# A change to a kernel

A Trainium2 kernel in Tile. Each change is traced through the code before it is run; then its result is given, and at the end why.

## The inputs

From the reference program:

~~~python
D_MODEL = 2048
BATCH = 1
SEQ = 512
DEPTH = 1
CHUNK = 64
N_META = 16
Q_BLOCK = 128
N_BRANCH = 2
BRANCH_WIDTH = D_MODEL // 2
HD_A = 128
H_A = BRANCH_WIDTH // HD_A
KV_A = H_A // 2
ROT_A = HD_A // 4
H_IDX = D_MODEL // 128
D_IDX = 64
ROT_IDX = D_IDX // 4
TOPK_MAX = 256
DK_B = 128
H_B = BRANCH_WIDTH // DK_B
DV_B = BRANCH_WIDTH // H_B
ROPE_THETA = 500000.0
EPS = 1e-6
SPLIT_SIZES = (H_A * HD_A, KV_A * HD_A, KV_A * HD_A, BRANCH_WIDTH,
               H_IDX * D_IDX, D_IDX, H_IDX,
               H_B * DK_B, H_B * DK_B, H_B * DV_B, BRANCH_WIDTH,
               N_BRANCH * D_MODEL)
N_IN = sum(SPLIT_SIZES)
kernel_name = "hybrid_dsa_hgrn2_gated_merge"
_drawn_inputs = setup_inputs
def setup_inputs(seed: int = 0) -> dict:
    key = jax.random.key(seed)
    ks = jax.random.split(key, 12)
    f32 = jnp.float32
    D = D_MODEL
    return {
        "x": jax.random.normal(ks[0], (BATCH, SEQ, D), f32),
        "meta_tokens": jax.random.normal(ks[1], (N_META, D), f32),
        "hgrn_lb_logits": 0.1 * jax.random.normal(ks[2], (DEPTH + 1, H_B * DK_B), f32),
        "norm_g": 1.0 + 0.02 * jax.random.normal(ks[3], (DEPTH, D), f32),
        "w_in": jax.random.normal(ks[4], (DEPTH, D, N_IN), f32) * D ** -0.5,
        "q_norm_g": 1.0 + 0.02 * jax.random.normal(ks[5], (DEPTH, HD_A), f32),
        "k_norm_g": 1.0 + 0.02 * jax.random.normal(ks[6], (DEPTH, HD_A), f32),
        "idx_k_norm_g": 1.0 + 0.02 * jax.random.normal(ks[7], (DEPTH, D_IDX), f32),
        "hgrn_out_norm_g": 1.0 + 0.02 * jax.random.normal(ks[8], (DEPTH, DV_B), f32),
        "w_branch": jax.random.normal(ks[9], (DEPTH, N_BRANCH, BRANCH_WIDTH, D), f32) * BRANCH_WIDTH ** -0.5,
        "w_out": jax.random.normal(ks[10], (DEPTH, D, D), f32) * D ** -0.5,
    }
def setup_inputs(seed=0):
    import zlib
    import numpy as np
    out = dict(_drawn_inputs(seed))
    spreads = {}
    factors = {'meta_tokens': 2.792,
     'hgrn_lb_logits': 8.0,
     'norm_g': 5.187,
     'q_norm_g': 8.0,
     'k_norm_g': 8.0,
     'idx_k_norm_g': 8.0,
     'hgrn_out_norm_g': 8.0}
    for name, (base, spread) in spreads.items():
        noise = np.random.default_rng([zlib.crc32(name.encode()), seed]).standard_normal(out[name].shape)
        drawn = base * np.exp(spread * noise) if base else spread * noise
        out[name] = __import__('jax').numpy.asarray(drawn.astype(out[name].dtype))
    for name, factor in factors.items():
        out[name] = (out[name] * factor).astype(out[name].dtype)
    return out
~~~

## The kernel

This version passes the check below. Parts that the changes do not touch are left out, as marked.

~~~python
from contextlib import ExitStack
import numpy as np
import concourse.bass as bass
import concourse.tile as tile
from concourse import mybir
from concourse._compat import with_exitstack
F32 = mybir.dt.float32
F32R = mybir.dt.float32r
BF16 = mybir.dt.bfloat16
U8 = mybir.dt.uint8
AF = mybir.ActivationFunctionType
OP = mybir.AluOpType
# ... lines 13 to 27 left out
WAIT = object()
# ... lines 29 to 33 left out
LAT = 180.0
# ... lines 35 to 39 left out
HA, HB, HC, HD = 0, 1, 2, 3
# ... lines 41 to 44 left out
class Core:
    def __init__(self, nc):
        self.nc = nc
        self.clk = {"pe": 0.0, "act": 0.0, "dve": 0.0, "pool": 0.0}
        self.wr = {}
        self.ac = {}
# ... lines 51 to 62 left out
        self.clk[eng] = e
# ... lines 64 to 88 left out
    def tr(self, out, in_, ident):
        self.nc.tensor.transpose(out, in_, ident)
        return self.at("pe", 107.0, [out], [in_])
    def act(self, out, in_, f, **kw):
        self.nc.scalar.activation(out, in_, f, **kw)
        outs = [out] + ([kw["accum_out"]] if "accum_out" in kw else [])
        ins = [in_] + [v for v in kw.values() if not isinstance(v, (int, float)) and v is not kw.get("accum_out")]
        c = 190 if "accum_out" in kw and self.more["act"] else 0
        return self.at("act", 60 + 0.833 * self.n(in_) + c, outs, ins)
    def tt(self, out, a, b, op):
        self.nc.vector.tensor_tensor(out, a, b, op=op)
        return self.at("dve", 65 + 1.042 * self.n(out), [out], [a, b])
# ... lines 101 to 127 left out
class Slots:
    def __init__(self, core, pool, tags, shape, space):
        self.core, self.pool, self.shape = core, pool, shape
        self.free = list(tags)
# ... lines 132 to 137 left out
    def get(self, name, dt=F32, home=None):
        assert self.free, "out of " + name
        now = self.core.clk["pe"]
        res = lambda x: int(x[1:]) % 4
        def key(x):
# ... lines 143 to 145 left out
            if home is None:
                return (wait, self.order.index(res(x)), self.last[x][0])
            return (wait + (0.0 if res(x) == home else 1500.0), self.last[x][0])
        t = min(self.free, key=key)
        self.free.remove(t)
        self.peak = max(self.peak, self.total - len(self.free))
        self.k += 1
        a = self.pool.tile(self.shape, dt, name=f"{name}_{self.k}", tag=t)
        nm = a.tensor.name
        self.tag[nm] = t
        self.core.ac[nm] = self.last[t]
        return a
    def put(self, *aps, late=0.0):
        for a in aps:
            nm = a.tensor.name
            t = self.tag.pop(nm)
# ... lines 162 to 167 stand in the diff
        for t in tags:
            self.last[t] = (self.core.clk["pe"], "pe")
@with_exitstack
def hybrid_kernel(ctx, tc, x, meta, vecs, w_in, rows, w_branch, w_out,
                  ident_d, tab_q, tab_a, tab_i, masks_d, out):
# ... lines 173 to 175 left out
    wp = ctx.enter_context(tc.tile_pool(name="weights", bufs=1))
    sp = ctx.enter_context(tc.tile_pool(name="slots", bufs=1))
    cp = ctx.enter_context(tc.tile_pool(name="consts", bufs=1))
    pp = ctx.enter_context(tc.tile_pool(name="psum", bufs=1, space=bass.MemoryType.PSUM))
    E = Core(nc)
    S = Slots(E, sp, [f"s{i}" for i in range(NSLOT)], [128, T], None)
    for i in range(NSLOT):
        sp.tile([128, T], F32, name=f"home{i}", tag=f"s{i}")
    B1 = Slots(E, pp, [f"b{i}" for i in range(6)], [128, 512], None)
    B2 = Slots(E, pp, ["c0"], [128, 2, 512], None)
    tasks, hold = [], []
    class Task:
        def __init__(self, gen, prio):
            self.gen, self.prio, self.t, self.done = gen, prio, 0.0, False
        def step(self):
# ... lines 191 to 196 left out
            if r is WAIT:
# ... lines 198 to 200 left out
    def spawn(gen, prio=1):
        t = Task(gen, prio)
        i = len(tasks)
        while i and tasks[i - 1].prio > prio:
            i -= 1
        tasks.insert(i, t)
        return t
    def pump(limit=3000.0):
        moved = True
        while moved:
            moved = False
            for t in list(tasks):
                now = E.clk["pe"]
                if t.prio > 5 and hold:
                    continue
                lim = limit if t.prio < 5 else 1200.0
                if t.t + MARGIN <= now and E.clk["dve"] < now + lim and E.clk["act"] < now + limit:
                    if not t.done and t.step():
                        moved = True
                        break
    def finish(t):
        while not t.done:
            pump(1e9)
# ... lines 224 to 228 left out
            else:
                assert any(u.step() for u in list(tasks)), "stuck"
    need = [2]
    def bank(name, ready=False):
        while len(B1.free) <= need[0] or ready and min(B1.last[t][0] for t in B1.free) > E.clk["pe"]:
            yield WAIT
        return B1.get(name)
    def pair(name, keep=0):
        while len(B2.free) <= keep:
            yield WAIT
        return B2.get(name)
    def ready():
        return sum(S.last[t][0] <= E.clk["pe"] for t in S.free)
    def slots(name, n=1, dt=F32, home=None):
        return [S.get(name, dt, home) for _ in range(n)]
    def slot(name, dt=F32, home=None):
        return S.get(name, dt, home)
    def lead(home, byte, turn=False):
        return (64 * home + byte + (DPO if turn else -DIST)) % 256 // 4
    X = {}
    blocks = [("m", NM, 0)] + [(b, 128, NM + 128 * b) for b in range(4)]
    def load_x(b, q):
        X[b] = slots("x", 4)
# ... lines 252 to 264 left out
    for c in range(2):
        s = wp.tile([128, 1088], F32, name=f"xm{c}", tag=f"wh{c}")[:, :1024]
        nc.sync.dma_start(s[:NM, :], meta[:, 1024 * c:1024 * c + 1024])
# ... lines 268 to 285 stand in the diff
        yield E.clk["pe"] + 3000.0
        for li, m in enumerate(LEVELS):
# ... lines 288 to 295 left out
    class Job:
        def __init__(self, kind, c0, nc_, meta=False, mv=None, kts=KT, done=None, req=None, n=0, pre=None):
            self.kind, self.c0, self.ncols, self.meta, self.kts = kind, c0, nc_, meta, kts
            self.done, self.req, self.n, self.pre = done, req, n, pre
# ... lines 300 to 302 left out
            for k0 in range(0, kts, step):
                ch = {"job": self, "k0": k0, "nk": step, "c0": c0, "ncols": nc_, "i": len(stream)}
                stream.append(ch)
                self.chunks.append(ch)
                ch["prep"] = len(preps_)
                preps_.append(ch)
    class Pair:
        def __init__(self, kind, c0, c1, k0, k1, nk, ncols, n=0, w=256, f=AF.Copy, done=None):
            self.kind, self.c0, self.n, self.done, self.nk, self.ncols = kind, c0, n, done, nk, ncols
            self.w, self.f = w, f
            self.meta, self.pre, self.req = False, None, None
            self.raw = {}
            for nm, c, k in (("11", c0, k0), ("21", c1, k0), ("22", c1, k1), ("12", c0, k1)):
                ch = self.raw[nm] = {"job": self, "k0": k, "nk": nk, "c0": c, "ncols": ncols, "i": len(stream)}
                stream.append(ch)
            self.ops = []
            for nm in ("11", "s2", "12", "s3", "s1", "22", "s4"):
                op = {"pair": self, "name": nm, "prep": len(preps_)}
                preps_.append(op)
                self.ops.append(op)
# ... lines 323 to 326 left out
    def load_chunk(ch):
        j, i = ch["job"], ch["i"]
# ... lines 329 to 394 left out
    def sum_1(pr):
        if not hasattr(pr, "s1"):
            load_upto(pr.raw["22"]["i"])
            pr.s1 = wp.tile([128, 1024], F32, name=f"sum1_{pr.raw['11']['i']}", tag="s1")
            E.tt(pr.s1, pr.raw["21"]["raw"], pr.raw["22"]["raw"], OP.add)
    def sum_2(pr):
        if not hasattr(pr, "s2"):
            pr.s2 = wp.tile([128, 1024], F32, name=f"sum2_{pr.raw['11']['i']}", tag="s2")
            E.tt(pr.s2, pr.s1, pr.raw["11"]["raw"], OP.add)
    def sum_3(pr):
        if not hasattr(pr, "s3"):
            pr.s3 = pr.raw["21"]["raw"]
            E.dma_add(pr.s3, pr.raw["11"]["raw"])
    def sum_4(pr):
        if not hasattr(pr, "s4"):
            pr.s4 = pr.raw["12"]["raw"]
            E.dma_add(pr.s4, pr.s2)
    def prep_op(k, op):
        pr, nm = op["pair"], op["name"]
        first = pr.raw["11"]["i"]
        load_upto(first + (0 if nm == "11" else 2 if nm == "s2" else 3))
        raw = {c: ch["raw"] for c, ch in pr.raw.items() if "raw" in ch}
        if nm in raw:
            src = raw[nm]
        else:
            for f in (sum_1, sum_2, sum_3, sum_4)[:int(nm[1]) if nm != "s1" else 1]:
                f(pr)
            src = {"s1": pr.s1, "s2": pr.s2, "s3": raw["21"], "s4": raw["12"]}[nm]
        home, half = HOME[nm]
        if pr.kind == "out":
            h, l = hi_lo(k, src, 1024, lead(0, MRES[MOP[nm]], True))
        else:
            h, l = hi_lo(k, src, 1024, lead(home, 1056 * half + 4 * (264 - pr.w)), 0 * (nm == "22"))
        w = pr.ncols
        op["h"], op["l"] = cut([h], w), cut(l, w)
        used = {"s3": 2, "22": 3, "s4": 4}.get(nm)
# ... lines 431 to 436 left out
    def turn_done():
        turned[0] -= 1
# ... lines 439 to 445 stand in the diff
        E.tt(lbt[:, :, 2], l1, lbt[:, :, 0], OP.subtract)
        yield E.act(lbt[:, :, 1:3], lbt[:, :, 1:3], AF.Exp)
# ... lines 448 to 453 left out
        turns["slots"] = slots("turns", 2)
        for n, o, nb, t in (("q", 64, 4, turns["slots"][0]), ("k", 128, 5, turns["slots"][1])):
            t = turns[n] = t[:, :64 * nb].rearrange("p (b d) -> p b d", b=nb)
# ... lines 457 to 463 stand in the diff
        p = NM if b == "m" else 128
        for c in range(4):
            xs, ac = X[b][c][:p, :512], st[b][:p, c:c + 1]
            if c % 2:
                E.dve([junk[c % 2], st[b]], [xs], 512, lambda v: v.scalar_tensor_tensor(
                    junk[c % 2][:p, :512], xs, 1.0, xs, op0=OP.mult, op1=OP.mult, accum_out=ac))
            else:
                E.act(junk[c % 2][:p, :512], xs, AF.Square, accum_out=ac)
# ... lines 472 to 481 left out
    hH, hL = [], []
# ... lines 483 to 487 left out
    def prep(half, kt):
        if half == 0:
            hH.append(slot("hH", F32R, (HA, HB)[kt // 8]))
            hL.append(slot("hL", F32R, (HA, HB)[kt // 8]))
        bs = ((("m", 0, 1)), (2, 3))[half]
        pb = B1.get("px")
        n = (272, 256)[half]
        for b in bs:
            p = NM if b == "m" else 128
            if b == "m":
                o = bass.AP(pb.tensor, pb.offset, [list(pb.ap[0]), [264, 2], [1, 8]])
            else:
                o = pb[:, 128 * (b % 2) + 8 - 8 * half:128 * (b % 2) + 136 - 8 * half]
            E.tr(o, X[b][kt // 4][:p, 128 * (kt % 4):128 * (kt % 4) + 128], ident[:p, :p])
        c = slice(272 * half, 272 * half + n)
        g = cvec[:, kt:kt + 1]
        E.act(hH[kt][:, c], pb[:, :n], AF.Copy, scale=g)
        E.stt(hL[kt][:, c], pb[:, :n], g, hH[kt][:, c].bitcast(F32), OP.mult, OP.subtract)
        B1.put(pb)
        if kt % 4 == 3:
            S.put(*[X[b][kt // 4] for b in bs if b != "m"])
    def norm_rope(ps, p, ntab, tab, name):
# ... lines 510 to 519 left out
        E.tt(yv, ps, r[:, 8:12, None].to_broadcast([p, 4, 128]), OP.mult)
# ... lines 521 to 529 left out
    CQ, SQ = cp.tile([128, 672], F32, name="CQ", tag="bias"), slot("sq")
    def ki_task(kw):
        pb = yield from pair("pki")
        E.tr(pb[:16, 1, :80], kw[:80, 0:16], ident[:80, :80])
        for b in range(4):
            e = E.tr(pb[:, 0, 80 * b:80 * b + 80], kw[:80, 16 + 128 * b:144 + 128 * b], ident[:80, :80])
# ... lines 536 to 547 left out
        r = sq[:, 320:340]
        E.red(r[:, 0:5], s)
        E.ts(r[:, 5:10], r[:, 0:5], 1.0 / 64, EPS, OP.mult, OP.add)
# ... lines 551 to 557 stand in the diff
        E.tt(t[:, :, 0:8], y[:, :, 8:16], tabI[:, :, 16:24], OP.mult)
        E.tt(t[:, :, 8:16], y[:, :, 0:8], tabI[:, :, 24:32], OP.mult)
        E.tt(y[:, :, 0:16], a, t, OP.add)
# ... lines 561 to 569 left out
        pb = yield from pair("pki")
        E.tr(pb[:, 0, 0:16], dm[:16, :128], ident[:16, :16])
        for b in range(4):
            e = E.tr(pb[:, b // 2, 16 + 128 * b:144 + 128 * b] if b < 2 else
# ... lines 574 to 576 left out
        for c0, n, v in ((0, 272, pb[:, 0, :272]), (272, 256, pb[:, 1, :256])):
            E.act(kkH[:, c0:c0 + n], v, AF.Copy)
            E.tt(kkL[:, c0:c0 + n], v, kkH[:, c0:c0 + n].bitcast(F32), OP.subtract)
        S.put(d, dm)
        B2.put(pb)
# ... lines 582 to 602 stand in the diff
        kkH, kkL = kk
        if not score:
            a, b, c = slots("score", 3)
            score.extend((a[:, 0:144], a[:, 144:416], b, c))
        for i in range(2):
            hd = 2 * j + i
            while len(B1.free) < need[0] + 2 or not B2.free or B2.last["c0"][0] > E.clk["pe"] or \
                    sorted(B1.last[t][0] for t in B1.free)[1] > E.clk["pe"]:
                yield WAIT
            p01, p2, p3 = B1.get("psc"), B1.get("psc"), B2.get("psc")
# ... lines 613 to 618 left out
                    E.mm(v, lq, kkH[:, c], True, False)
                    e = E.mm(v, lq, kkL[:, c], False, True)
            yield e
# ... lines 622 to 627 stand in the diff
                for qt, o in qts:
                    kq = KQ[qt]
                    sc, rv, w = score[qt][:, :kq], r[:, o:o + kq], wi[:, qt, hd:hd + 1]
                    if hd == 0:
                        e = E.ts(sc, rv, w, None, OP.mult)
                    else:
                        e = E.stt(sc, rv, w, sc, OP.mult, OP.add)
# ... lines 635 to 640 stand in the diff
            first_bias()
            for qt in range(4):
                topk_tasks.append(spawn(topk_task(qt), 6))
# ... lines 644 to 648 left out
    def first_bias():
        t = cp.tile([128, 1344], BF16, name="bias", tag="bias")
        E.ac[t.tensor.name] = E.ac[CQ.tensor.name]
        for k in KQ:
            o = sum(b.shape[1] for b in bias)
            bias.append(t[:, o:o + k])
    def topk_task(qt):
        while qt > 1 and not topk_tasks[qt - 2].done:
            yield WAIT
# ... lines 658 to 674 left out
        first_two.append(qt)
# ... lines 676 to 696 left out
        for I in range(4):
# ... lines 698 to 703 left out
    def room(n, keep=4):
        while len(S.free) < n + keep:
            yield WAIT
# ... lines 707 to 710 left out
        S.put(tile, late=9000.0)
# ... lines 712 to 715 left out
        S.put(tb, late=9000.0)
        stored.add(key)
    def back_T(y, p, pbv):
        for b in range(4):
            e = E.tr(pbv[:, p * b:p * b + p], y[:p, 128 * b:128 * b + 128], ident[:p, :p])
        return e
    def split_T(dst, dl, src, gcol, n):
        sc = gq1[:, gcol:gcol + 1]
        E.act(dst[:, :n], src[:, :n], AF.Copy, scale=sc)
        return E.stt(dl[:, :n], src[:, :n], sc, dst[:, :n].bitcast(F32), OP.mult, OP.subtract)
    def tokens(src, x, d, tab, name):
        yield from room(1)
# ... lines 728 to 732 left out
        S.put(tb, late=9000.0)
        yield E.clk["pe"] + 8000.0
        yield from room(3)
# ... lines 736 to 742 stand in the diff
            E.act(sq[:, 128 * c:128 * c + 128].rearrange("p (I i) -> p I i", I=4), inner(y, 4, c), AF.Square,
                  accum_out=r[:, c:c + 1])
# ... lines 745 to 749 left out
        E.tt(yv, yv, r[:, None, 8:12, None].to_broadcast([128, 4, 4, 32]), OP.mult)
# ... lines 751 to 760 left out
        yield e
        return y
# ... lines 763 to 769 stand in the diff
        spawn(fan_out(kd_[g][:, 16:528], tb, e, ("k", g)), 0)
        if g < 3:
            turn_done()
        else:
            yield from room(3)
            pb = yield from bank("pkm")
            for i in range(4):
                e = E.tr(pb[:16, 128 * i:128 * i + 128], KM[:, 16 * i:16 * i + 16], ident)
            yield e
            y, e = yield from norm_rope(pb[:16].rearrange("p (b d) -> p b d", b=4), 16, 4,
                                        turns["k"][:16, 4:5, :].to_broadcast([16, 4, 64]), "km")
            B1.put(pb)
# ... lines 782 to 784 left out
            pb = yield from bank("pkm")
# ... lines 786 to 790 left out
            B1.put(pb)
            spawn(keep_out([(kd_[i][:, 0:16], m[:, 16 * i:16 * i + 16]) for i in range(4)], m, e, "km"), 0)
    def va_task(g, xv):
        yield from room(1)
# ... lines 795 to 797 left out
        spawn(fan_out(vd_[g], tb, e, ("v", g)), 0)
        if g == 3:
            yield E.clk["pe"] + 4000.0
            yield from room(2)
            pm = yield from bank("pvm")
            for i in range(4):
                e = E.tr(pm[:16, 128 * i:128 * i + 128], VX[:, 16 * i:16 * i + 16], ident)
            yield e
            a, b = slots("vm", 2, F32R)
            E.act(a[:16, :512], pm[:16], AF.Copy)
            e = E.tt(b[:16, :512], pm[:16], a[:16, :512].bitcast(F32), OP.subtract)
            B1.put(pm)
# ... lines 810 to 814 left out
    def vs_task():
        while len(stored) < 18:
            yield WAIT
        yield from room(9)
        vx3.extend((slot("vS", F32R), slot("pS", F32R), slot("pS", F32R), slot("v3")))
# ... lines 820 to 824 left out
    zad = [tc.dram_tile([128, 512], F32, name=f"zad{h}") for h in range(8)]
    yd = [tc.dram_tile([128, 512], F32, name=f"yd{h}") for h in range(8)]
    def spill(dst, s, e, key=None):
        yield e
        nc.sync.dma_start(dst, s[:, :512])
        S.put(s, late=9000.0)
        if key:
            y_out.add(key)
    y_out, kept = set(), {}
    small = [cp.tile([128, 16], F32, name=f"small{i}") for i in range(2)]
# ... lines 835 to 841 stand in the diff
        spawn(fan_out(qd_[h], tb, e, ("q", h)), 0)
        turn_done()
# ... lines 844 to 855 left out
    def att_task(h):
        g = h // 2
        while not vx3 or h and h - 1 not in got or not topk_done():
            yield WAIT
        if h:
            yield from room(7 if h % 2 == 0 else 3, 6)
            fetch(h)
            yield E.clk["pe"] + 10000.0
        else:
            yield from room(6, 6)
# ... lines 866 to 874 left out
        while h and att.get(h - 1, 0) < 2 or len(S.free) < 8:
            yield WAIT
        sm = small[h % 2]
        ps, pbs, vs = {}, {}, {}
        for qt in (3, 2, 1, 0):
            kq = KQ[qt]
            sl = slice(128 * qt, 128 * qt + 128)
            if kq > 512:
                pb = yield from pair("plg")
                parts = [(pb[:, c, :264], slice(264 * c, 264 * c + 264)) for c in range(2)]
                vs[qt] = pb[:, :, :264]
            else:
                if qt:
                    pb = yield from bank("plg", True)
# ... lines 889 to 1011 left out
    zd = [tc.dram_tile([128, 512], F32, name=f"zd{h}") for h in range(8)]
# ... lines 1013 to 1017 left out
    def hgrn_task(h, prev):
        while prev and not prev.done:
            yield WAIT
        while not all(i in hg[h] for i in ("q", "k")):
# ... lines 1022 to 1028 left out
        at = AT[0]
# ... lines 1030 to 1056 left out
        def update(li, k, qa, kn, qn):
            m = LEVELS[li]
            lo = 0 if m < 16 else 16
# ... lines 1060 to 1150 left out
        sq, on = slot("hsq"), slot("on")
# ... lines 1152 to 1168 left out
    def vt_task(h, vx):
# ... lines 1170 to 1175 left out
        S.put(vb, late=9000.0)
        yield E.clk["pe"] + 7000.0
        while not S.free:
            yield WAIT
        hg[h]["vt"] = slot("vt")
        nc.sync.dma_start(hg[h]["vt"][:, :512], fd[2 * h + 1])
    def gate_task(h, on, z):
        while ready() < 2:
            yield WAIT
# ... lines 1185 to 1188 left out
        S.put(ob, late=9000.0)
        yield E.clk["pe"] + 7000.0
        while not S.free:
            yield WAIT
        on = slot("ot")
# ... lines 1194 to 1197 left out
        if h < 6:
            spawn(spill(yd[h], z, e, ('y', h)), 0)
# ... lines 1200 to 1203 left out
    def silu_mul(b, name):
        s = slot(name)
        E.act(s[:, :512], b, AF.Sigmoid)
        E.tt(s[:, :512], b, s[:, :512], OP.mult)
        B1.put(b)
        return s
    def copy_pair(b, name):
# ... lines 1211 to 1214 left out
        B1.put(*b)
        return s
    def d_kiwi(b):
# ... lines 1218 to 1221 left out
        E.act(s[:80, 272:528], b[:80, 1, :256], AF.Copy)
        B2.put(b)
# ... lines 1224 to 1238 stand in the diff
        return t.rearrange("p (a b) -> p a b", a=2)
    def d_ka(g):
        def f(x):
            E.act(meta8(KM[:, 16 * g:16 * g + 16]), halves(x)[:, :, 0:8], AF.Copy)
            spawn(ka_task(g, x), 1)
        return f
    def d_va(g):
        def f(x):
            E.act(meta8(VX[:, 16 * g:16 * g + 16]), halves(x)[:, :, 0:8], AF.Copy)
            spawn(va_task(g, x), 1)
        return f
    def d_qa(h):
        return lambda x: spawn(q_task(h, x), 1)
    def silu(g, name):
        s = main_slot(name)
        E.act(s[:, :512], g[:, :512], AF.Sigmoid)
        e = E.tt(s[:, :512], g[:, :512], s[:, :512], OP.mult)
        S.put(g)
        return s, e
    def d_qb(h):
        def f(g):
            if not hg.setdefault("lb", 0):
                hg["lb"] = 1
                spawn(lb_task(), 1)
            hg.setdefault(h, {})["q"] = silu(g, "hq")[0]
        return f
    def d_fb(h):
        def f(g):
# ... lines 1267 to 1274 left out
            if h == 0:
                assert {"km", "vm"} <= stored
                AT.append(slot("attn"))
                E.pool([MT], [], 128, lambda v: v.memset(MT, 0.0))
                E.pool([AT[0]], [], T // 2, lambda v: v.memset(AT[0], 0.0))
            hg_tasks.append(spawn(hgrn_task(h, hg_tasks[-1] if hg_tasks else None), 1))
        return f
    def d_ib(h):
        def f(g):
            E.act(VM[h % 2].rearrange("p (a b) -> p a b", a=2), halves(g)[:, :, 0:8], AF.Copy)
            spawn(vt_task(h, g), 1)
# ... lines 1286 to 1341 stand in the diff
        while not S.free:
            pump(1e9)
            if not S.free:
                E.clk["pe"] += 200
                assert E.clk["pe"] < 4e6, "no slot for " + name
        return slot(name)
    def run_pair(pr, nxt, late, last):
        w = pr.w
        bk, W, V = {}, slice(0, w), slice(w, 2 * w)
        for i, (wn, tn, bn, on_) in enumerate(SEVEN):
            op = pr.ops[i]
            split_upto(op["prep"] + 2)
            if not on_:
# ... lines 1355 to 1362 stand in the diff
                E.mm(b, op["h"][k], tl, False, False, loose=True)
                E.mm(b, op["l"][k], th, False, k == 7, loose=True)
                pump(1500.0 if i in (0, 1, 4) and k > 2 else 3000.0)
            if i == 0:
                p1 = main_slot("p1")
            elif i == 1:
                E.tt(p1[:, V], p1[:, W], b, OP.subtract)
            elif i == 3:
                E.tt(p1[:, W], b, p1[:, W], OP.subtract)
                B1.put(bk["y"])
            elif i == 4:
                g2 = main_slot("g2")
                E.tt(g2[:, V], p1[:, W], b, OP.subtract)
            elif i == 5:
                E.tt(g2[:, W], p1[:, W], b, OP.add)
                B1.put(bk["w"])
            elif i == 6:
                E.tt(g1[:, V], p1[:, V], b, OP.add)
                B1.put(bk["z"])
                S.put(p1)
            if i == 1:
                sum_4(pr)
# ... lines 1385 to 1389 left out
            if late:
                late.pop(0)()
            if i == 2:
                g1 = main_slot("g1")
                E.act(g1[:, W], b, pr.f)
                B1.put(bk["x"])
            elif i == 5:
                late.append(lambda g=g2: pr.done[1](g))
            elif i == 6:
                late.append(lambda g=g1: pr.done[0](g))
            if pr is pairs[-2] and i == 2:
                fetch(0, 0)
            if last:
                if i == 2:
                    fetch(0, 1)
                    first_y.extend(load_y(4, 6, nc.gpsimd))
                elif i == 3:
                    S.put(*hH[:8], *hL[:8])
                    for h in range(8):
                        yH[1, h], yL[1, h] = slots("yH", 2, F32R, YHOME[1])
# ... lines 1410 to 1416 left out
                    S.put(*[t for k in range(8) for t in TB[k]["tiles"][:2]])
                elif i == 5:
                    S.put(*[TB[k]["tiles"][2] for k in range(8)])
# ... lines 1420 to 1438 left out
    def run_out(pr, nxt):
        c, r, al = pr.c0, pr.n, slice(0, 512)
# ... lines 1441 to 1449 left out
        for i, (wn, tn, _, _) in enumerate(SEVEN):
# ... lines 1451 to 1538 left out
    def m_task(k):
        while len(S.free) < 7 + (k > 3) or k > 5 and not od.get("go"):
            yield WAIT
        r1, r2 = merged[k], merged[k + 8]
        lo, hi, al = slice(0, 256), slice(256, 512), slice(0, 512)
        t, u = slots("mt", 2)
        E.tt(t[:, lo], r1[:, lo], r1[:, hi], OP.subtract)
        E.tt(r1[:, hi], r1[:, hi], r2[:, hi], OP.subtract)
        yield E.tt(t[:, hi], t[:, lo], r2[:, hi], OP.add)
        e = E.tt(u[:, lo], r2[:, lo], t[:, hi], OP.subtract)
        yield e
        o = {}
        for nm, src in (("a", r1), ("b", r2), ("c", t)):
            h, l = o[nm] = [at_byte(t, MRES[nm]) for t in slots("mh", 2, F32R, (2,) if nm == "c" else (0, 1))]
            E.act(h[:, al], src[:, al], AF.Copy)
            e = E.tt(l[:, al], src[:, al], h[:, al].bitcast(F32), OP.subtract)
# ... lines 1555 to 1557 left out
        E.act(h[:, lo], u[:, lo], AF.Copy)
        e = E.tt(h[:, hi], u[:, lo], h[:, lo].bitcast(F32), OP.subtract)
        S.put(u)
        (ah, al_), (bh, bl), (ch, cl) = o["a"], o["b"], o["c"]
        TM[k] = {"11": (ah[:, lo], al_[:, lo]), "t3": (ah[:, hi], al_[:, hi]),
                 "21": (bh[:, lo], bl[:, lo]), "22": (bh[:, hi], bl[:, hi]),
                 "t1": (ch[:, lo], cl[:, lo]), "t2": (ch[:, hi], cl[:, hi]), "t4": (h[:, lo], h[:, hi])}
        yield e
    m_tasks = []
    def d_br(n, j):
        def f(b):
# ... lines 1569 to 1572 left out
            else:
# ... lines 1574 to 1577 left out
                if j > 7:
                    m_tasks.append(spawn(m_task(j - 8), 5 if j > 13 else 3))
            B1.put(b)
# ... lines 1581 to 1583 left out
    def d_gate(n, j, c0):
        def f(g):
            E.act(g[:, c0:512], g[:, c0:512], AF.Sigmoid)
            nc.sync.dma_start(gd[n][j], g[:, :512])
            S.put(g, late=9000.0)
# ... lines 1589 to 1595 stand in the diff
                load_gates(n, p + 1)
            elif n == 1:
                load_gates(0, 0)
        return f
# ... lines 1600 to 1607 stand in the diff
                   ((C_QB, d_qb), (C_ZB, d_zp), (C_ZA, d_za), (C_QA, d_qa)))
    gates = [(n, j) for n in (1, 0) for j in range(0, 16, 2)]
    def gate_pair():
        n, j = gates.pop(0)
# ... lines 1612 to 1615 left out
    for h in range(0, 8, 2):
        two(A[h], A[h + 1])
        if h == 4:
            jobs[-1].pre = lambda: spawn(consts(), 2)
    for g in range(4):
        two((C_KA + 128 * g, d_ka(g)), (C_VA + 128 * g, d_va(g)), w=264)
        if g == 2:
            jobs[-1].pre = lambda: spawn(make_masks(), 2)
# ... lines 1624 to 1626 left out
    for h in range(8):
# ... lines 1628 to 1630 left out
        if h == 0:
            jobs[-1].pre = lambda: E.more.update(act=130.0, dve=85.0)
        for _ in range((1,1,1,2,1,2,1,2)[h]):
            gate_pair()
    while gates:
        gate_pair()
    jobs[-1].pre = lambda: (first_y.extend(load_y(0, 4, nc.gpsimd)), spawn(vs_task(), 1),
                            [spawn(att_task(h), 1) for h in range(8)])
    pairs = [j for j in jobs if j.kind == "pair"]
    for n in (1, 0):
        for p in range(8):
            for i in range(2):
                j = p + 8 * i
                jobs.append(Job("br", 128 * j, 128, kts=8, n=n, done=d_br(n, j), req=None if i else req_br(n, p)))
    jobs[-1].pre = lambda: [f(jobs[ji]) for f in (sum_1, sum_2, sum_3)]
    for c in range(4):
        jobs += [Pair("out", 512 * c, 512 * c + 256, 4 * r, 8 + 4 * r, 4, 256, n=r) for r in range(2)]
# ... lines 1648 to 1651 left out
    def mm3(o, ch, kk, kt, mh, ml, a, z):
# ... lines 1653 to 1672 left out
        for _ in range(n):
# ... lines 1674 to 1690 left out
        for kt in range(KT):
# ... lines 1692 to 1710 left out
        E.clk[k] = max(E.clk[k], E.clk["pe"]) + (2500.0 if k in ("dve", "act") else 0.0)
    npair, late, ahead = 0, [], []
    first_out = min(i for i, j in enumerate(jobs) if j.kind == "out")
    for ji, job in enumerate(jobs[2:], 3):
# ... lines 1715 to 1726 left out
        if job.kind == "out":
            if ji - 1 == first_out:
                OB.extend(B1.get("po") for _ in range(6))
                OB.append(B2.get("po")[:, 0])
                load_xq(0)
            nxt = jobs[ji] if ji < len(jobs) else None
            run_out(job, nxt)
            continue
        while len(B1.free) < 1 + job.meta:
            pump(1e9)
            if len(B1.free) < 1 + job.meta:
                E.clk["pe"] += 200
        if job.meta:
            b = [B1.get("pg"), B1.get("pg")]
            parts = [(b[c][:, :264], slice(264 * c, 264 * c + 264)) for c in range(2)]
        else:
            b = B1.get("pg")
            parts = [(b[:job.ncols, :], slice(0, 512))]
            if job.kind == "in":
                parts = [(b[:job.ncols, :].rearrange("p (a b) -> p a b", a=2), None)]
        if job.kind == "br" and job.n == 0 and job.c0 in (0, 1024):
            ahead.append((job, b))
# ... lines 1749 to 1751 left out
            for kt in range(8):
                while (0, kt) not in yL or not pv_tasks[kt].done:
                    pump(1e9)
                    if (0, kt) not in yL or not pv_tasks[kt].done:
                        E.clk["pe"] += 200
                for j, o in ahead:
                    mm6(o, j.chunks[0], kt, yH[0, kt], yL[0, kt], kt == 0, kt == 7)
                    pump()
# ... lines 1760 to 1762 left out
        for ch in job.chunks:
            split_upto(ch["prep"] + 2)
            for kk_ in range(ch["nk"]):
                kt = ch["k0"] + kk_
                if job.kind == "in":
                    mh, ml = hH[kt], hL[kt]
                else:
                    mh, ml = yH[job.n, kt], yL[job.n, kt]
                if job.kind == "br":
                    mm6(b, ch, kk_, mh, ml, kt == 0, kt == 7)
                    pump()
                    continue
# ... lines 1775 to 1780 stand in the diff
        "ident", "tab_q", "tab_a", "tab_i", "masks"]
_OUTS = [((1, 512, 2048), "float32")]
# ... lines 1783 to 1787 left out
def _tok(a):
    r = np.zeros((128, 5, a.shape[1]), np.float32)
# ... lines 1790 to 1792 left out
def _shape_consts():
    ca, sa = _rope(32)
    ci, si = _rope(16)
    tab_a = _tok(np.concatenate([ca, ca, -sa, sa], 1))
# ... lines 1797 to 1802 left out
    for m in LEVELS:
# ... lines 1804 to 1806 left out
        parts.append(mk)
    masks = np.concatenate(parts, 1).astype(np.float32)
    return {"ident": np.eye(128, dtype=np.float32), "tab_q": np.ascontiguousarray(tab_q),
            "tab_a": tab_a, "tab_i": tab_i, "masks": masks}
def kernel(**inputs):
    import concourse.bacc as _bacc
    import concourse.tile as _tile
    from concourse.bass_utils import run_bass_kernel_spmd as _run
# ... lines 1815 to 1818 left out
    data = {
# ... lines 1820 to 1823 left out
        "rows": c(np.concatenate([i["idx_k_norm_g"][0], qg[:32], swap(qg), kg[:32], swap(kg)])[None]),
# ... lines 1825 to 1828 left out
    for name in _INS:
        a = data[name]
        arrays[f"in_{name}_dram"] = a
        args.append(nc.dram_tensor(f"in_{name}_dram", a.shape, mybir.dt.from_np(a.dtype), kind="ExternalInput").ap())
    for k, (shape, dtype) in enumerate(_OUTS):
        dt = mybir.dt.from_np(np.dtype(dtype))
        args.append(nc.dram_tensor(f"out_{k}_dram", shape, dt, kind="ExternalOutput").ap())
# ... lines 1836 to 1839 left out
~~~

## The check

Each version is built for the chip and then run in the instruction-level simulator with its race detector on. The run must end, and the outputs must be finite and agree with the reference within bounds. A version can fail by a data race, a semaphore race, a deadlock, NaN or inf, wrong values, a read of memory that it has not written, or a refusal by the build. The simulator fills memory that was never written with NaN and refuses most reads of bytes that still belong to an earlier tile. Tile gives a tile its slot at its first write; tiles of one tag take their slots in the order in which the code first writes them, while other ready work may be reordered; a deadlock over slots is found when the kernel is built.

## Change 1, to the kernel above

~~~diff
--- before.py
+++ after.py
@@ -162,6 +162,14 @@
             w = self.core.ac.get(nm, (0.0, "pe"))
             self.last[t] = (max(w[0], self.core.clk["pe"]) + late, "dma") if late else w
             self.free.append(t)
+    def again(self, a, name, dt):
+        nm = a.tensor.name
+        t = self.tag.pop(nm)
+        self.k += 1
+        b = self.pool.tile(self.shape, dt, name=f"{name}_{self.k}", tag=t)
+        self.tag[b.tensor.name] = t
+        self.core.ac[b.tensor.name] = self.core.ac[nm]
+        return b
     def add(self, tags):
         self.free += tags
         self.total += len(tags)
@@ -268,18 +276,14 @@
         X["m"] += [s[:, 0:512], s[:, 512:1024]]
     load_x(1, nc.sync)
     MT = cp.tile([128, 256], F32, name="MT")
-    tabs = slots("tabs", 1)
-    tabA = tabs[0][:, 0:320].rearrange("p (b d) -> p b d", b=5)
-    RB = tabs[0][:, 320:512]
     tabI = MT[:, 0:160].rearrange("p (b d) -> p b d", b=5)
     wi = MT[:, 160:224].rearrange("p (b d) -> p b d", b=4)
     masks = cp.tile([128, 256], U8, name="masks")
     def load_consts():
-        nc.sync.dma_start(RB, rows.to_broadcast([128, 192]))
+        nc.sync.dma_start(CQ[:, 512:576], rows[:, 0:64].to_broadcast([128, 64]))
         nc.sync.dma_start(tabI, tab_i)
         nc.sync.dma_start(CQ[:, :512], tab_q[:, :512])
         nc.sync.dma_start(SQ[:, :512], tab_q[:, 512:])
-        nc.sync.dma_start(tabA, tab_a)
     def make_masks():
         mf = slot("mf")
         nc.sync.dma_start(mf[:, :448], masks_d)
@@ -439,7 +443,14 @@
         if not turned[0]:
             S.put(*turns["slots"])
     def consts():
-        yield E.clk["pe"] + 3000.0
+        while not S.free:
+            yield WAIT
+        tabs = slot("tabs")
+        tabA = tabs[:, 0:320].rearrange("p (b d) -> p b d", b=5)
+        RB = tabs[:, 320:512]
+        nc.sync.dma_start(RB, rows.to_broadcast([128, 192]))
+        nc.sync.dma_start(tabA, tab_a)
+        yield E.clk["pe"] + 6000.0
         l0, l1 = cvec[:, 16:24], cvec[:, 24:32]
         E.tt(lbt[:, :, 0], l0, l1, OP.max)
         E.tt(lbt[:, :, 1], l0, lbt[:, :, 0], OP.subtract)
@@ -457,7 +468,7 @@
             E.tt(t[:, :, 0:32], tabA[:, :nb, 0:32], RB[:, None, o:o + 32].to_broadcast([128, nb, 32]), OP.mult)
             E.tt(t[:, :, 32:64], tabA[:, :nb, 32:64], RB[:, None, o + 32:o + 64].to_broadcast([128, nb, 32]),
                  OP.mult)
-        S.put(tabs[0])
+        S.put(tabs)
     st = {b: fp.tile([128, 8], F32, name=f"st{b}") for b, _, _ in blocks}
     junk = slots("junk", 2)
     def norm_x(b):
@@ -551,7 +562,7 @@
         e = E.ptt(r[:, 10:15], r[:, 5:10], mhalf[:, 0:5], OP.pow)
         yield e
         E.tt(y, y, r[:, 10:15, None].to_broadcast([128, 5, 64]), OP.mult)
-        E.tt(y, y, RB[:, None, 0:64].to_broadcast([128, 5, 64]), OP.mult)
+        E.tt(y, y, CQ[:, None, 512:576].to_broadcast([128, 5, 64]), OP.mult)
         a = sq[:, 0:80].rearrange("p (b d) -> p b d", b=5)
         t = sq[:, 80:160].rearrange("p (b d) -> p b d", b=5)
         E.tt(a, y[:, :, 0:16], tabI[:, :, 0:16], OP.mult)
@@ -582,21 +593,28 @@
         kk.extend((kkH, kkL))
     score = []
     idx_left = [8]
+    idx_on = [0, 0]
     def idx_task(j, xq):
-        a, b = slot("qpx"), slot("qxc")
+        while not S.free or idx_on[0] < j:
+            yield WAIT
+        a, b = slot("qpx"), xq
         n = 512
         mask = [(i + 8 if i < 8 else (i - 8 if i < 16 else i)) for i in range(32)]
         E.dve([a], [xq], n, lambda v: v.stream_shuffle(a[:, :n], xq[:, :n], mask))
         E.tt(b[:, :n], xq[:, :n], CQ[:, :n], OP.mult)
         E.tt(a[:, :n], a[:, :n], SQ[:, :n], OP.mult)
         e = E.tt(b[:, :n], a[:, :n], b[:, :n], OP.add)
-        S.put(a, xq)
-        yield e
+        S.put(a)
+        yield e
+        while len(S.free) < (2 if not idx_on[1] else 7):
+            yield WAIT
         st_ = slots("qst", 2, F32R)
+        idx_on[1] += 1
         for i, (hi, lo) in enumerate(((slice(0, 64), slice(64, 128)), (slice(64, 128), slice(0, 64)))):
             E.act(st_[i][hi, :n], b[hi, :n], AF.Copy)
             e = E.tt(st_[i][lo, :n], b[hi, :n], st_[i][hi, :n].bitcast(F32), OP.subtract)
         S.put(b)
+        idx_on[0] += 1
         yield e
         while not kk:
             yield WAIT
@@ -622,6 +640,8 @@
             for n, p, pool, v, qts in ((416, p01, B1, p01[:, :416], ((0, 0), (1, 144))),
                                        (400, p2, B1, p2[:, :400], ((2, 0),)),
                                        (528, p3, B2, p3[:, :, :264], ((3, 0),))):
+                while not S.free:
+                    yield WAIT
                 r = slot("rl")
                 E.act(r[:, :n].rearrange("p (a b) -> p a b", a=2) if n == 528 else r[:, :n], v, AF.Relu)
                 pool.put(p)
@@ -635,6 +655,7 @@
                 S.put(r)
                 yield E.clk["pe"]
         S.put(*st_)
+        idx_on[1] -= 1
         idx_left[0] -= 1
         if not idx_left[0]:
             S.put(kkH, kkL, SQ)
@@ -736,7 +757,7 @@
         y = slot(name + "y")
         nc.sync.dma_start(y[:, :512], d)
         yield E.clk["pe"] + 9000.0
-        yield from room(1, 3)
+        yield from room(1, 2)
         sq = slot(name + "s")
         r = y[:, 512:528]
         for c in range(4):
@@ -763,7 +784,7 @@
     def ka_task(g, xk):
         y = yield from tokens({(0, 256): xk[:, 8:264], (2, 256): xk[:, 272:528]}, xk, kd_[g][:, 16:528],
                               "k", "ka")
-        yield from room(1)
+        yield from room(1, 2)
         tb = slot("kT")
         e = turn(tb, {(0, 512): y[:, :512]}, 4, True)
         S.put(y)
@@ -835,7 +856,7 @@
     SC = 128.0 ** -0.5
     def q_task(h, xq):
         y = yield from tokens({(0, 512): xq[:, :512]}, xq, qd_[h], "q", "qa")
-        yield from room(1)
+        yield from room(1, 2)
         tb = slot("qT")
         e = turn(tb, {(0, 512): y[:, :512]}, 4, True)
         S.put(y)
@@ -1224,15 +1245,14 @@
         spawn(ki_task(s), 0)
     def d_qi(j):
         def f(b):
-            s = slot("xqi")
+            s = main_slot("xqi")
             E.act(s[:, :512], b, AF.Copy)
             B1.put(b)
             spawn(idx_task(j, s), 1)
         return f
     def d_za(h):
         def f(g):
-            s, e = silu(g, "zs")
-            spawn(spill(zad[h], s, e), 0)
+            spawn(spill(zad[h], g, E.act(g[:, :512], g[:, :512], AF.Silu)), 0)
         return f
     hg_tasks = []
     def meta8(t):
@@ -1286,56 +1306,55 @@
         return f
     def d_zb(h):
         def f(b):
-            s = silu_mul(b, "hz")
+            s = slot("hz")
+            E.act(s[:, :512], b, AF.Silu)
+            B1.put(b)
             hg.setdefault(h, {})["z"] = 1
-            spawn(spill(zd[h], s, E.clk["dve"] + LAT), 0)
+            spawn(spill(zd[h], s, E.clk["act"] + LAT), 0)
         return f
     def d_zp(h):
         def f(g):
-            s, e = silu(g, "hz")
             hg.setdefault(h, {})["z"] = 1
-            spawn(spill(zd[h], s, e), 0)
+            spawn(spill(zd[h], g, E.act(g[:, :512], g[:, :512], AF.Silu)), 0)
         return f
-    TB = {}
+    TB, placed = {}, []
     def tops_task(i):
         lo, hi, al = slice(0, 264), slice(264, 528), slice(0, 528)
         for k in range(4 * i, 4 * i + 4):
-            while len(S.free) < (min(10, 6 + idx_left[0]) if idx_left[0] else 6) or k > 3 and k - 4 not in TB:
+            while len(S.free) < 4 or k > 3 and k - 4 not in TB:
                 yield WAIT
-            if k % 2 == 0:
-                t3 = slot("t3")
-            r1, r2, t1 = slots("tr", 3)
-            c = r2
-            d = t3[:, 264 * (k % 2):264 * (k % 2) + 264]
-            E.tt(r1[:, al], hH[k][:, al].bitcast(F32), hL[k][:, al].bitcast(F32), OP.add)
-            yield E.tt(r2[:, al], hH[8 + k][:, al].bitcast(F32), hL[8 + k][:, al].bitcast(F32), OP.add)
-            E.tt(t1[:, lo], r1[:, lo], r1[:, hi], OP.subtract)
-            E.tt(t1[:, hi], t1[:, lo], r2[:, hi], OP.add)
-            E.tt(d, r1[:, hi], r2[:, hi], OP.subtract)
-            e = E.tt(c[:, lo], r2[:, lo], t1[:, hi], OP.subtract)
-            S.put(r1)
-            yield e
-            a, b, t4 = slots("tT", 2, F32R, HC) + [slot("tT", F32R, HD)]
-            E.act(a[:, al], t1[:, al], AF.Copy)
-            E.act(t4[:, lo], c[:, lo], AF.Copy)
-            E.tt(b[:, al], t1[:, al], a[:, al].bitcast(F32), OP.subtract)
-            e = E.tt(t4[:, hi], c[:, lo], t4[:, lo].bitcast(F32), OP.subtract)
-            S.put(t1, c)
+            t, u = slots("tr", 2, F32, HC)
+            v = slot("tr", F32, HD)
+            E.tt(u[:, al], hH[k][:, al].bitcast(F32), hL[k][:, al].bitcast(F32), OP.add)
+            yield E.tt(v[:, al], hH[8 + k][:, al].bitcast(F32), hL[8 + k][:, al].bitcast(F32), OP.add)
+            E.tt(u[:, lo], u[:, lo], u[:, hi], OP.subtract)
+            E.tt(t[:, hi], u[:, lo], v[:, hi], OP.add)
+            E.tt(v[:, lo], v[:, lo], t[:, hi], OP.subtract)
+            yield E.tt(v[:, hi], u[:, hi], v[:, hi], OP.subtract)
+            a, b = S.again(t, "tT", F32R), S.again(u, "tT", F32R)
+            E.act(a[:, lo], u[:, lo], AF.Copy)
+            E.act(b[:, hi], t[:, hi], AF.Copy)
+            E.tt(b[:, lo], u[:, lo], a[:, lo].bitcast(F32), OP.subtract)
+            e = E.tt(a[:, hi], t[:, hi], b[:, hi].bitcast(F32), OP.subtract)
+            t4 = S.again(v, "tT", F32R)
             TB[k] = {"11": (hH[k][:, lo], hL[k][:, lo]), "t3": (hH[k][:, hi], hL[k][:, hi]),
                      "21": (hH[8 + k][:, lo], hL[8 + k][:, lo]), "22": (hH[8 + k][:, hi], hL[8 + k][:, hi]),
-                     "t1": (a[:, lo], b[:, lo]), "t2": (a[:, hi], b[:, hi]), "t4": (t4[:, lo], t4[:, hi]),
-                     "tiles": (a, b, t4), "t3f": d, "t3s": t3}
+                     "t1": (a[:, lo], b[:, lo]), "t2": (b[:, hi], a[:, hi]), "t4": (t4[:, hi], t4[:, lo]),
+                     "tiles": (a, b, t4), "v": v}
             yield e
     def place_t3(k):
         while k not in TB:
             pump(1e9)
             if k not in TB:
                 E.clk["pe"] += 200
-        h, l = TB[k]["t3"]
-        E.act(h, TB[k]["t3f"], AF.Copy)
-        E.tt(l, TB[k]["t3f"], h.bitcast(F32), OP.subtract)
-        if k % 2:
-            S.put(TB[k]["t3s"])
+        (h, l), d = TB[k]["t3"], TB[k]["v"][:, 264:528]
+        E.act(h, d, AF.Copy)
+        E.tt(l, d, h.bitcast(F32), OP.subtract)
+        placed.append(k)
+    def place_t4(k):
+        (p, q), c = TB[k]["t4"], TB[k]["v"][:, 0:264]
+        E.act(p, c, AF.Copy)
+        E.tt(q, c, p.bitcast(F32), OP.subtract)
     SEVEN = (("11", "11", "x", 0), ("s2", "t2", "y", 0), ("12", "21", "x", 1), ("s3", "t3", "y", 1),
              ("s1", "t1", "z", 0), ("22", "t4", "w", 0), ("s4", "22", "z", 1))
     def main_slot(name):
@@ -1355,8 +1374,10 @@
                 bk[bn] = B1.get("p" + bn)
             b = bk[bn][:, W]
             for k in range(8):
-                if pr is pairs[0] and i == 1:
+                if pr is pairs[0] and i == 1 and k not in placed:
                     place_t3(k)
+                if pr is pairs[0] and i == 3:
+                    place_t4(k)
                 th, tl = (t[:, 264 - w:264] for t in (TB[k][tn] if i else (hH[k], hL[k])))
                 st_ = k == 0 and not on_
                 E.mm(b, op["h"][k], th, st_, False, loose=True)
@@ -1589,7 +1610,7 @@
         return f
     t_task, first_y = [], []
     def pre_t():
-        t_task.extend(spawn(tops_task(i), 2) for i in range(2))
+        t_task.extend(spawn(tops_task(i), 1) for i in range(2))
     def req_br(n, p):
         def f():
             if p < 7:
@@ -1600,8 +1621,9 @@
     jobs = [Job("in", C_KI, 80, True, done=d_kiwi)]
     jobs += [Job("in", C_QI + 128 * j, 128, done=d_qi(j)) for j in range(8)]
     jobs += [Job("in", C_ZB + 128 * h, 128, done=d_zb(h)) for h in range(NZ)]
-    jobs[3].pre = pre_t
+    jobs[2].pre = pre_t
     jobs[-1].pre = lambda: (sum_1(jobs[ji]), sum_2(jobs[ji]), hold.append(1))
+    plain = list(jobs)
     def two(a, b, **kw):
         jobs.append(Pair("pair", a[0], b[0], 0, 8, 8, 128, done=(a[1], b[1]), **kw))
     Q, Z, A, QA = ([(c + 128 * h, d(h)) for h in range(8)] for c, d in
@@ -1775,6 +1797,8 @@
                 for o, c in parts:
                     u, v = (t[:, c] if c else halves(t)[:, :, 8:264] for t in (mh, ml))
                     mm3(o, ch, kk_, kt, u, v, kt == 0, kt == job.kts - 1)
+                if job is plain[-1] and kt > 7 and kt - 8 in TB:
+                    place_t3(kt - 8)
                 pump()
         job.done(b)
 _INS = ["x", "meta", "vecs", "w_in", "rows", "w_branch", "w_out",
~~~

### Trace

1. The hunks, in diff order.
 - `Slots.again`: a second tile on the tag of a live tile, with no `put`.
 - `tabs`: the global slot goes. `RB` for the index norm becomes `CQ[:, 512:576]`, and `tab_a` is no longer loaded in `load_consts`.
 - `consts`: takes the slot, loads `RB` and `tabA`, and puts `tabs` back.
 - `ki_task`: reads `CQ[:, None, 512:576]`.
 - `idx_task`: works in place in `xq`, adds waits for free slots and the `idx_on` counters; the `rl` slot gets a wait.
 - `tokens`, `ka_task`, `q_task`: `room` keeps 2.
 - `d_qi` uses `main_slot`; `d_za`, `d_zb`, `d_zp` use `AF.Silu`, mostly in place.
 - `tops_task`: three slots per k, with `again` on all three; `place_t3` is altered and `place_t4` is new.
 - `run_pair`: `place_t3` where k is not yet placed, `place_t4` at i == 3.
 - `pre_t` priority and position, `plain`, and `place_t3` in the last plain job.

2. `CQ[:, 512:576]`. `CQ` is [128, 672], so columns 512 to 575 are inside it. The writer is `nc.sync.dma_start(CQ[:, 512:576], rows[:, 0:64].to_broadcast([128, 64]))`, and the neighbouring load fills `CQ[:, :512]`, so the two are disjoint. `rows` begins with `idx_k_norm_g[0]`, which is 64 wide: the same values as the old `RB[:, 0:64]`. The reader in `ki_task` uses the same tile, so Tile orders it behind the DMA. Closed by the new DMA line.

3. `consts`. Are `tabA` and `RB` still visible where they are used? The q/k loop that reads `tabA[:, :nb, 0:32]` and `RB[:, None, o:o + 32]` lies before `S.put(tabs)` in the same generator, so the locals serve it. `o` is 64 and 128, with 64 columns each, inside the 192 columns of `RB`; `tabs[:, 320:512]` has 192 columns. Both DMAs precede the reads. This place closes on that.

4. `idx_task`. For j = 0, `idx_on[0] < 0` is false; task 0 sets it to 1 after `S.put(b)`, then task 1 may go, up to j = 7. The shuffle reads `xq` into `a` before `b` (now `xq`) is multiplied in place; both are Vector instructions on tracked tiles, so Tile supplies the wait. `a` becomes a·SQ, and `b` becomes their sum. `S.put(b)` follows the last split. `idx_on[1]` rises after `st_` is taken and falls after `S.put(*st_)`. The values equal the old ones.

5. Silu. `E.act(g[:, :512], g[:, :512], AF.Silu)` is elementwise with identical input and output. The Trainium skill lists `Silu` among the activation functions, and g·sigmoid(g) is what the old pair computed. `E.act` returns its end time, which `spill` waits on. For `d_zb` the PSUM bank is put after the read. No fault follows here.

6. `place_t3` earlier. It overwrites `hH[k][:, 264:528]` and the same part of `hL[k]`. In the last plain job the call comes at kt = 8 for k = 0 and at kt = 15 for k = 7, after the matmuls of kt = 0 to 7 that read those halves. `k in TB` implies that `tops_task` has already issued its reads of `hH[k]`. The first pair at i = 0 reads `t[:, 264 - w:264]`, the low half only. What is not placed there is placed at i == 1, and the reader, "s3", is at i = 3. The order closes.

7. `tops_task`, first trip, k = 0, with t in slot A, u in slot B, v in slot C. Arithmetic first. u = r1, v = r2; u[lo] becomes r1lo − r1hi = t1; t[hi] = t1 + r2hi = t2; v[lo] = r2lo − t2 = t4; v[hi] = r1hi − r2hi = t3. The old block gave the same four. The splits are a[lo], b[lo] for t1 and b[hi], a[hi] for t2, as `TB[k]` names them. The bytes look arranged so that each write falls on a dead half or in place. The arithmetic is right if a lies over t and b over u at once.

8. Does Tile let a lie over t while t is live? `again` calls `self.pool.tile(self.shape, dt, name=..., tag=t)`. It makes a new tile, not a view: `sp` has `bufs=1`, so each tag has one slot. A tile gets its slot at its first write, and the earlier tile's release depends on all its accessors. Take these lines in order:
 `E.act(a[:, lo], u[:, lo], AF.Copy)` is the first write of a. It needs A, so t must be released.
 `E.act(b[:, hi], t[:, hi], AF.Copy)` reads t, so t's release waits for it. It is also b's first write, which needs B, so u must be released.
 u's accessors include the first of these lines, and also `E.tt(b[:, lo], u[:, lo], ...)`.
 So the first waits for the second through t, and the second waits for the first through u. That is a cycle of two instructions.

9. Is the cycle avoided by some other order? The first writes of a and b can be swapped, but each still needs the other tile's reader to finish. Further, `E.tt(a[:, hi], t[:, hi], b[:, hi]...)` reads t while writing a, whose slot exists only once t is gone: an accessor of t that cannot run before a has its slot. `E.tt(b[:, lo], u[:, lo], ...)` does the same for u. No order satisfies this. Python bookkeeping does not help: `again` moves `self.tag` and copies `self.core.ac`, which are the kernel's own records, and nothing tells Tile that the two tiles may be live on the same bytes at once.

10. The third use, `t4 = S.again(v, "tT", F32R)`. Its first write is in `place_t4`: `E.act(p, c, AF.Copy)`, where p is `t4[:, hi]` and c is `TB[k]["v"][:, 0:264]`. That one instruction reads v and needs v's slot, so it waits for a release that waits for itself. The reads of v in `place_t3` come earlier in the code and are no obstacle. This trip fails alone even if step 8 did not, and each k from 0 to 7 repeats it.

11. Could it show instead as a read of another tile's bytes? That would require Tile to hand slot A to a before t's later readers. The release depends on every accessor, so the slot is not handed over. The remaining changed places, the `room` thresholds, `main_slot` and the new waits, only shift when the generators proceed; some of their deciding lines are left out, and the cycle does not depend on them.

12. Weighing. Steps 2 to 6 close. Steps 8 to 10 find waits over slots that no schedule can satisfy, from the first trip of `tops_task` on. A deadlock over slots is found when the kernel is built, so it precedes any simulated value. The forecast is a deadlock; what stays uncertain is whether the builder treats a second tile on a live tag otherwise than these rules give.

Verdict before the run: it deadlocks (chance of passing: 9 in 100).

### Result

The version deadlocked.

~~~text
DeadlockException: Deadlock detected!
Tile tT_83_1018 (needed by I-1020, InstActivation from kernel.py::93) is waiting for a slot of tag 's66' of pool 'slots' (bufs=1); all of that tag's slots are held by tr_74_928.
Tile raw15_1035 (needed by I-1036, InstDMACopy from kernel.py::338) is waiting for a slot of tag 'raw3' of pool 'weights' (bufs=1); all of that tag's slots are held by raw9_500.
If the tiles on a line above must be live at the same time, raise bufs= for their tag or give some of them another tag.
  line 1860, in kernel: with _tile.TileContext(nc) as tc:
~~~

## Trying a fix

Steps 8 to 10 found it. `tT_83_1018`, needed by the activation I-1020, is likely `a` from `again`; `tr_74_928`, which holds `s66`, is then `t`. `raw15_1035` behind `raw9_500` likely only follows. The repair must supply F32R views of the live tiles.

~~~diff
--- before.py
+++ after.py
@@ -163,12 +163,6 @@
             self.last[t] = (max(w[0], self.core.clk["pe"]) + late, "dma") if late else w
             self.free.append(t)
-    def again(self, a, name, dt):
-        nm = a.tensor.name
-        t = self.tag.pop(nm)
-        self.k += 1
-        b = self.pool.tile(self.shape, dt, name=f"{name}_{self.k}", tag=t)
-        self.tag[b.tensor.name] = t
-        self.core.ac[b.tensor.name] = self.core.ac[nm]
-        return b
+    def again(self, a, dt):
+        return a[:, :].bitcast(dt)
     def add(self, tags):
         self.free += tags
@@ -1332,14 +1326,14 @@
             E.tt(v[:, lo], v[:, lo], t[:, hi], OP.subtract)
             yield E.tt(v[:, hi], u[:, hi], v[:, hi], OP.subtract)
-            a, b = S.again(t, "tT", F32R), S.again(u, "tT", F32R)
+            a, b = S.again(t, F32R), S.again(u, F32R)
             E.act(a[:, lo], u[:, lo], AF.Copy)
             E.act(b[:, hi], t[:, hi], AF.Copy)
             E.tt(b[:, lo], u[:, lo], a[:, lo].bitcast(F32), OP.subtract)
             e = E.tt(a[:, hi], t[:, hi], b[:, hi].bitcast(F32), OP.subtract)
-            t4 = S.again(v, "tT", F32R)
+            t4 = S.again(v, F32R)
             TB[k] = {"11": (hH[k][:, lo], hL[k][:, lo]), "t3": (hH[k][:, hi], hL[k][:, hi]),
                      "21": (hH[8 + k][:, lo], hL[8 + k][:, lo]), "22": (hH[8 + k][:, hi], hL[8 + k][:, hi]),
                      "t1": (a[:, lo], b[:, lo]), "t2": (b[:, hi], a[:, hi]), "t4": (t4[:, hi], t4[:, lo]),
-                     "tiles": (a, b, t4), "v": v}
+                     "tiles": (t, u, v), "v": v}
             yield e
     def place_t3(k):
~~~

No second tile waits for a release now. Reads and writes stay on `t`, `u` and `v`, so Tile orders them by bytes, and each write falls on a dead half or exactly on its own input. `put` receives the three original tiles, whose tags are still recorded. The main risk is a build that refuses F32R matmul operands in a tile that F32 instructions also wrote. A second slot cycle around `raw3` is less likely. A pass is somewhat more likely than not. Chance of passing: 66 in 100.

The patched version was refused by the build.

~~~text
DOES NOT COMPILE: [INTERNAL_ERROR] [NCC_INLA001] Unhandled exception with message: === BIR verification failed ===
Reason: Instruction output is consumed by FP32r matmult I-2108 but is not rounded to FP32r
Instruction: I-931
Opcode: TensorTensor
Instruction Source: (TensorTensor: I-931)Source Kernel "kernel:"File "kernel.py",line 99
Output index: 0
Argument AP:
Access Pattern: [[528,128],[1,528]]
Offset: 0
Memory Location: {tr_75_929}@SB<0,105344>(128x2112)#Internal DebugInfo: <tr_75_929||[128, 528]>
[cut]
~~~

### A second try, on top of the first

The slot deadlock no longer shows; the first patch fell short. The build says that I-931, a TensorTensor, writes the whole 528 columns of `tr_75_929` unrounded, and that the FP32r matmult I-2108 consumes that output. The tile is likely `u`: `E.tt(u[:, al], ...)` stores F32 there, and `b` is an F32R view of it. A later F32R write over the bytes does not satisfy the verifier. `t` and `v` mix dtypes the same way. So matmul operands need F32R tiles of their own, without a third live scratch. `u` can hold t1 and t3 and `v` r2lo and t2; once t1 is split, t4 goes to `u[:, lo]` and `v` is free. Three slots per k remain, and `place_t4` swaps `u` for an F32R tile. The message is cut.

~~~diff
--- before.py
+++ after.py
@@ -163,6 +163,4 @@
             self.last[t] = (max(w[0], self.core.clk["pe"]) + late, "dma") if late else w
             self.free.append(t)
-    def again(self, a, dt):
-        return a[:, :].bitcast(dt)
     def add(self, tags):
         self.free += tags
@@ -1316,24 +1314,23 @@
         lo, hi, al = slice(0, 264), slice(264, 528), slice(0, 528)
         for k in range(4 * i, 4 * i + 4):
-            while len(S.free) < 4 or k > 3 and k - 4 not in TB:
+            while len(S.free) < (7 if idx_left[0] else 5) or k > 3 and k - 4 not in TB:
                 yield WAIT
-            t, u = slots("tr", 2, F32, HC)
-            v = slot("tr", F32, HD)
+            a, b = slots("tT", 2, F32R, HC)
+            u, v = slots("tr", 2)
             E.tt(u[:, al], hH[k][:, al].bitcast(F32), hL[k][:, al].bitcast(F32), OP.add)
             yield E.tt(v[:, al], hH[8 + k][:, al].bitcast(F32), hL[8 + k][:, al].bitcast(F32), OP.add)
             E.tt(u[:, lo], u[:, lo], u[:, hi], OP.subtract)
-            E.tt(t[:, hi], u[:, lo], v[:, hi], OP.add)
-            E.tt(v[:, lo], v[:, lo], t[:, hi], OP.subtract)
-            yield E.tt(v[:, hi], u[:, hi], v[:, hi], OP.subtract)
-            a, b = S.again(t, F32R), S.again(u, F32R)
+            E.tt(u[:, hi], u[:, hi], v[:, hi], OP.subtract)
+            yield E.tt(v[:, hi], u[:, lo], v[:, hi], OP.add)
             E.act(a[:, lo], u[:, lo], AF.Copy)
-            E.act(b[:, hi], t[:, hi], AF.Copy)
+            E.act(a[:, hi], v[:, hi], AF.Copy)
             E.tt(b[:, lo], u[:, lo], a[:, lo].bitcast(F32), OP.subtract)
-            e = E.tt(a[:, hi], t[:, hi], b[:, hi].bitcast(F32), OP.subtract)
-            t4 = S.again(v, F32R)
+            E.tt(b[:, hi], v[:, hi], a[:, hi].bitcast(F32), OP.subtract)
+            e = E.tt(u[:, lo], v[:, lo], v[:, hi], OP.subtract)
+            S.put(v)
             TB[k] = {"11": (hH[k][:, lo], hL[k][:, lo]), "t3": (hH[k][:, hi], hL[k][:, hi]),
                      "21": (hH[8 + k][:, lo], hL[8 + k][:, lo]), "22": (hH[8 + k][:, hi], hL[8 + k][:, hi]),
-                     "t1": (a[:, lo], b[:, lo]), "t2": (b[:, hi], a[:, hi]), "t4": (t4[:, hi], t4[:, lo]),
-                     "tiles": (t, u, v), "v": v}
+                     "t1": (a[:, lo], b[:, lo]), "t2": (a[:, hi], b[:, hi]),
+                     "tiles": (a, b), "v": u}
             yield e
     def place_t3(k):
@@ -1347,10 +1344,13 @@
         placed.append(k)
     def place_t4(k):
-        (p, q), c = TB[k]["t4"], TB[k]["v"][:, 0:264]
+        t4, c = main_slot("tT", F32R, HD), TB[k]["v"][:, 0:264]
+        p, q = TB[k]["t4"] = (t4[:, 0:264], t4[:, 264:528])
         E.act(p, c, AF.Copy)
         E.tt(q, c, p.bitcast(F32), OP.subtract)
+        S.put(TB[k]["v"])
+        TB[k]["tiles"] += (t4,)
     SEVEN = (("11", "11", "x", 0), ("s2", "t2", "y", 0), ("12", "21", "x", 1), ("s3", "t3", "y", 1),
              ("s1", "t1", "z", 0), ("22", "t4", "w", 0), ("s4", "22", "z", 1))
-    def main_slot(name):
+    def main_slot(name, dt=F32, home=None):
         while not S.free:
             pump(1e9)
@@ -1358,5 +1358,5 @@
                 E.clk["pe"] += 200
                 assert E.clk["pe"] < 4e6, "no slot for " + name
-        return slot(name)
+        return slot(name, dt, home)
     def run_pair(pr, nxt, late, last):
         w = pr.w
~~~

The tiles `a`, `b` and `t4` now have F32R writers only, and each scratch tile is released after its last reader, so neither refusal should return. The four combinations keep their operands. The new risk is room: each k briefly holds four slots, then three, and `place_t4` needs one spare. The waits of 7 and 5 leave three and one free, but a shifted timetable may exhaust slots in left-out code. A pass is likelier than not. Chance of passing: 69 in 100.

The patched version passed the check.

The run confirms that the patched version builds and computes right values in the simulator; it was not run on a chip. The patch cures the slot cycle and the unrounded operands. The first try said that the repair must supply F32R views of the live tiles; it need not, and separate F32R tiles passed. It gives up `again` and the in-place splits, and raises the wait in `tops_task` from 4 free slots to 7 or 5. Whether those thresholds are needed was not tested alone, and they rest partly on left-out code. The printed code shows no other place to mend.

## Why change 1 failed

The rule that decides the deadlock comes from `bufs=1`, the stated slot rule and the message: a new tile on the tag gets the slot only when the old tile is released, after all its accessors. Before the change, `a`, `b` and `t4` took slots of their own while `t1` and `c` were live, and `S.put(t1, c)` followed the last reads.

The first try met a second rule, from the build's message about I-931: a TensorTensor's output that an FP32r matmult consumes has to be rounded to FP32r. An F32R view of a tile that F32 instructions also write did not meet it. The old separate tiles, written only through F32R, protected these lines there too.

On a chip. The build stops while the instructions are being ordered, so no program exists and nothing reaches a chip.

The trace in hindsight. The forecast was right, and the cause it reached is the reported one. Steps 8 and 9 decided it. Step 10's further fault, `t4` over `v`, is not shown by the message, which names one `tT` tile; by the same rule it would also block (not run). The patched version does not have it, since `place_t4` takes its own slot and puts the scratch tile afterwards. The result settles the doubt left in step 12: the builder does not treat a second tile on a live tag as an alias. The trace did not weigh whether the same bytes of one tile may hold F32 scratch and then F32R operands; the first try showed that the build refuses this. The deadlocked run tested nothing of steps 2 to 6; the patched version passed with those hunks in place, though none was run alone.

To carry over. When a change makes a second tile on the tag of a tile still in use, in a pool with `bufs=1`, list every accessor of the old tile, reads and writes, and check that each can finish before the new tile's first write; an instruction that reads the old tile and writes the new one cannot. Before turning the second tile into a view, check that no F32 `E.tt` or `E.act` writes anywhere in that same tile if an F32R matmul reads it.
